# A change to a kernel

A Trainium2 kernel in Tile. Each change is traced through the code before it is run; then its result is given, and at the end why.

## The inputs

From the reference program:

~~~python
D_MODEL = 1024
BATCH = 1
SEQ = 1024
DEPTH = 2
N_A = DEPTH // 2
N_B = DEPTH - N_A
HEAD_DIM = 64
MIX_WIDTH = D_MODEL
MEM_HEADS = 4
MEM_WIDTH = MEM_HEADS * HEAD_DIM
MEM_LEN = 256
CONV_CH = MIX_WIDTH - MEM_WIDTH
CONV_K = 3
NSA_HEADS = CONV_CH // HEAD_DIM
NSA_KV_GROUPS = 2
NSA_HPG = NSA_HEADS // NSA_KV_GROUPS
N_BRANCH = 3
NSA_Q_WIDTH = NSA_HEADS * HEAD_DIM
NSA_GATE_WIDTH = NSA_HEADS * N_BRANCH
CMP_LEN = 32
CMP_STRIDE = 16
CMP_HIDDEN = 256
SEL_BLOCK = 64
SEL_TOPK = 16
N_LOCAL_SEL = 2
WINDOW = 512
Q_BLOCK = 128
REL_BUCKETS = 32
REL_MAX_DIST = 1024
FF_DIM = 4 * D_MODEL
EPS = 1e-6
NEG = -1e30
FORCE_SCORE = 1e4
kernel_name = "yoco_shortconv_nsa_hybrid"
_drawn_inputs = setup_inputs
def setup_inputs(seed: int = 0) -> dict:
    key = jax.random.key(seed)
    ks = jax.random.split(key, 22)
    def nrm(k, shape, scale):
        return jax.random.normal(k, shape, jnp.float32) * scale
    def gain(k, shape):
        return 1.0 + 0.1 * jax.random.normal(k, shape, jnp.float32)
    a_in = 3 * CONV_CH + MEM_WIDTH
    b_in = NSA_Q_WIDTH + NSA_GATE_WIDTH + MEM_WIDTH
    return {
        "x": nrm(ks[0], (BATCH, SEQ, D_MODEL), 1.0),
        "mem": nrm(ks[1], (BATCH, MEM_LEN, D_MODEL), 1.0),
        "mix_norm": gain(ks[2], (DEPTH, D_MODEL)),
        "a_w_in": nrm(ks[3], (N_A, D_MODEL, a_in), D_MODEL ** -0.5),
        "a_conv_w": nrm(ks[4], (N_A, CONV_K, CONV_CH), CONV_K ** -0.5),
        "b_w_in": nrm(ks[5], (N_B, D_MODEL, b_in), D_MODEL ** -0.5),
        "b_q_gain": gain(ks[6], (N_B, HEAD_DIM)),
        "kv_norm": gain(ks[7], (D_MODEL,)),
        "w_kv_shared": nrm(ks[8], (D_MODEL, 6 * NSA_KV_GROUPS * HEAD_DIM), D_MODEL ** -0.5),
        "k_gain": gain(ks[9], (N_BRANCH, HEAD_DIM)),
        "cmp_pos": nrm(ks[10], (2, CMP_LEN, HEAD_DIM), 0.1),
        "cmp_w1": nrm(ks[11], (2, CMP_LEN * HEAD_DIM, CMP_HIDDEN), (CMP_LEN * HEAD_DIM) ** -0.5),
        "cmp_w2": nrm(ks[12], (2, CMP_HIDDEN, HEAD_DIM), CMP_HIDDEN ** -0.5),
        "rel_bias": nrm(ks[13], (REL_BUCKETS, NSA_HEADS), 0.5),
        "mem_norm": gain(ks[14], (D_MODEL,)),
        "mem_w_kv": nrm(ks[15], (DEPTH, D_MODEL, 2 * MEM_WIDTH), D_MODEL ** -0.5),
        "mem_q_gain": gain(ks[16], (DEPTH, HEAD_DIM)),
        "mem_k_gain": gain(ks[17], (DEPTH, HEAD_DIM)),
        "w_out": nrm(ks[18], (DEPTH, MIX_WIDTH, D_MODEL), MIX_WIDTH ** -0.5),
        "mlp_norm": gain(ks[19], (DEPTH, D_MODEL)),
        "w_up": nrm(ks[20], (DEPTH, D_MODEL, FF_DIM), D_MODEL ** -0.5),
        "w_down": nrm(ks[21], (DEPTH, FF_DIM, D_MODEL), FF_DIM ** -0.5),
    }
def setup_inputs(seed=0):
    import zlib
    import numpy as np
    out = dict(_drawn_inputs(seed))
    spreads = {}
    factors = {'b_q_gain': 8.0,
     'kv_norm': 3.485,
     'k_gain': 8.0,
     'cmp_pos': 3.876,
     'mem_norm': 7.456,
     'mem_q_gain': 8.0,
     'mem_k_gain': 8.0}
    for name, (base, spread) in spreads.items():
        noise = np.random.default_rng([zlib.crc32(name.encode()), seed]).standard_normal(out[name].shape)
        drawn = base * np.exp(spread * noise) if base else spread * noise
        out[name] = __import__('jax').numpy.asarray(drawn.astype(out[name].dtype))
    for name, factor in factors.items():
        out[name] = (out[name] * factor).astype(out[name].dtype)
    return out
~~~

## The kernel

This version passes the check below. Parts that the changes do not touch are left out, as marked.

~~~python
import heapq
import math
from contextlib import ExitStack
import concourse.bass as bass
import concourse.tile as tile
from concourse import mybir
from concourse._compat import with_exitstack
F32 = mybir.dt.float32
F32R = mybir.dt.float32r
AF = mybir.ActivationFunctionType
# ... lines 11 to 22 stand in the diff
CH = 512
KT = D // 128
HD = 64
EPS = 1e-6
# ... lines 27 to 30 left out
NY = 127
XC = 16 * NY
WP = XA + XB
# ... lines 34 to 36 left out
C_MIXG, C_MLPG, C_KVG, C_MEMG = 0, 16, 32, 40
# ... lines 38 to 41 left out
def f(ap):
    return ap.bitcast(F32)
# ... lines 44 to 46 left out
        self.now = 0.0
        self.held = {e: [] for e in "AVP"}
        self.threads = []
    def pe(self, cost):
        self.now += cost
# ... lines 52 to 54 left out
        for engine, cost in ops:
# ... lines 56 to 66 left out
    def spawn(self, gen):
        th = [gen, 0.0, False]
        self.threads.append(th)
        return th
# ... lines 71 to 99 left out
def mmc(n):
    return (n if n >= 256 else 4 * n) / 2400
def vc(n):
    return 0.07 + n / 960
def ac(n):
    return 0.2 + n / 1200
@with_exitstack
def trunk(ctx: ExitStack, tc: tile.TileContext, a, out):
    nc = tc.nc
    consts = ctx.enter_context(tc.tile_pool(name="consts", bufs=1))
    sb = ctx.enter_context(tc.tile_pool(name="sb", bufs=1))
    psum = ctx.enter_context(tc.tile_pool(name="psum", bufs=1, space=bass.MemoryType.PSUM))
# ... lines 112 to 120 stand in the diff
    DMA.dma_start(prm, a["prm"])
    half = consts.tile([128, 8], F32, name="half")
    V.memset(half, -0.5)
    qg = consts.tile([128, 1], F32, name="qg")
    V.tensor_scalar(qg, prm[:, C_BQG:C_BQG + 1], HD ** -0.5, None, op0=OP.mult)
    mqg = consts.tile([128, 2], F32, name="mqg")
    V.tensor_scalar(mqg, prm[:, C_MQG:C_MQG + 2], HD ** -0.5, None, op0=OP.mult)
    nkg = consts.tile([128, 2], F32, name="nkg")
# ... lines 129 to 131 left out
    nmkg = consts.tile([128, 2], F32, name="nmkg")
# ... lines 133 to 135 left out
    def scratch(name, shape, dt=F32):
        return dram.tile(shape, dt, name=name)
    xsd = [[scratch(f"xsd{c}_{k}", [128, CH]) for k in range(KT)] for c in range(2)]
    yd = [[[scratch(f"yd{l}_{c}_{t}", [128, 2, CH]) for t in range(8)] for c in range(2)]
          for l in range(2)]
    qd = [[scratch(f"qd{c}_{t}", [128, 2, CH]) for t in range(6)] for c in range(2)]
    mqd = [[[scratch(f"mqd{l}_{c}_{t}", [128, 2, CH]) for t in range(2)] for c in range(2)]
           for l in range(2)]
    kd = [scratch(f"kd{b}", [128, 2, S]) for b in range(2)]
    vd = scratch("vd", [S, 4, 128])
# ... lines 146 to 148 left out
    mkd = [[scratch(f"mkd{l}_{t}", [128, 2, 256]) for t in range(2)] for l in range(2)]
    mvd = [scratch(f"mvd{l}", [256, 4, 128]) for l in range(2)]
# ... lines 151 to 153 left out
    iss = Issue()
    chain, spawn = iss.chain, iss.spawn
    def tmp(name="tmp"):
        return sb.tile([128, CH], F32, name=name, tag="tmp", bufs=TM)
    class Banks:
        def __init__(self, tag, n):
            self.tag, self.n, self.free = tag, n, [0.0] * n
        def get(self):
            yield lambda: bool(self.free)
            yield heapq.heappop(self.free)
            return psum.tile([128, 512], F32, name=self.tag, tag=self.tag, bufs=self.n)
        def put(self, t):
            heapq.heappush(self.free, t)
    class Room:
        def __init__(self, tag, n, shape):
            self.tag, self.n, self.shape = tag, n, shape
        def get(self, shape=None, dt=F32, keep=0):
            yield lambda: self.left > keep
            self.left -= 1
            return self.tile(shape, dt)
        def tile(self, shape=None, dt=F32):
            return sb.tile(shape or self.shape, dt, name=self.tag, tag=self.tag, bufs=self.n)
        def put(self, k=1):
            self.left += k
    def room(tag, n, shape):
# ... lines 179 to 185 stand in the diff
    class Flag:
        def __init__(self, t=None):
            self.t = t
        def wait(self):
            yield lambda: self.t is not None
            yield self.t
    def split(src, H, L):
        ACT.activation(H, src, AF.Copy)
        V.tensor_tensor(L, src, f(H), op=OP.subtract)
    def three(ps, wH, wL, xH, xL, start, stop):
        PE.matmul(ps, wH, xH, start=start, stop=False)
        PE.matmul(ps, wH, xL, start=False, stop=False)
        PE.matmul(ps, wL, xH, start=False, stop=stop)
    units, dma_done, split_done = [], {}, {}
# ... lines 200 to 205 stand in the diff
        if n < len(units) and n not in split_done:
            w_dma(n)
# ... lines 208 to 215 stand in the diff
        w_dma(n + WB)
        w_dma(n + WB + 1)
        H, L, t = split_done[n]
        yield t
        return [x.rearrange("p (k c) -> p k c", c=cols) for x in (H, L)]
    class Tiles(list):
        pass
    def dense(n, hs, evac, is_late=False, nk=KT, ntok=CH):
        ps = yield from mm.get()
        for k in range(nk):
            if k % 4 == 0:
                H, L = yield from w_get(n + k // 4)
# ... lines 228 to 236 left out
    def token_r(sq, rhs, nv, scale, at, npart=128, ntok=CH):
        nt = ntok // 128
        yield at
        ps = yield from trb.get()
        for j in range(nt):
            PE.matmul(ps[:, nv * j:nv * (j + 1)], sq[:npart, 128 * j:128 * (j + 1)], rhs[:npart],
                      start=True, stop=True)
        iss.pe(0.05 * nt)
        ms = sb.tile([128, 8], F32, name="ms", tag="ms", bufs=4)
        V.tensor_scalar(ms[:, :nt * nv], ps[:, :nt * nv], scale, EPS, op0=OP.mult, op1=OP.add)
        r = sb.tile([128, 8], F32, name="r", tag="rr", bufs=8)
        POOL.tensor_tensor(r[:, :nt * nv], ms[:, :nt * nv], half[:, :nt * nv], op=OP.pow)
# ... lines 249 to 269 stand in the diff
        acc = (yield from raws.get())[:, 0]
        for k in range(KT):
            x, t = yield from xs(k)
# ... lines 273 to 276 left out
            else:
# ... lines 278 to 280 left out
                t = chain(("A", ac(ntok)), ("V", vc(ntok)))
        getattr(xs, "close", int)()
        yield from row_r(key, acc, t, ntok)
# ... lines 284 to 290 stand in the diff
        trb.put(t)
        R[key] = (rs, t)
    def p_tile(k):
        return (sb.tile([128, CH], F32R, name="pH", tag="pH", bufs=8),
                sb.tile([128, CH], F32R, name="pL", tag="pL", bufs=8))
    def q_tile(k=0):
        return (sb.tile([128, CH], F32R, name="qH", tag="qH", bufs=8),
                sb.tile([128, CH], F32R, name="qL", tag="qL", bufs=8))
    def s_tiles():
        res = []
        for tag, w, bufs in (("ks", 4, 1), ("kw", 4, 1), ("vs", 2, 1), ("vw", 2, 1), ("T", 2, 2), ("T", 2, 2)):
            t = sb.tile([128, w, CH], F32R, name="sh", tag=tag, bufs=bufs)
            res += [t[:, i] for i in range(w)]
        return lambda k: (res[2 * k], res[2 * k + 1])
    def late_norm(key, xs, g0, tiles):
        hs = Hs[key]
# ... lines 307 to 309 left out
        for k in range(KT):
# ... lines 311 to 314 left out
            H, L = tiles(k)
# ... lines 316 to 320 left out
            else:
# ... lines 322 to 324 left out
                t = chain(("A", ac(CH)), ("V", vc(CH)))
        yield from row_r(key, acc, t)
    def late(gen):
# ... lines 328 to 334 stand in the diff
        yield t
        for k in range(KT):
            x, t = yield from xs(k)
            yield t
            h = tmp("h")
            V.scalar_tensor_tensor(h[:, :ntok], x, prm[:, g0 + k:g0 + k + 1], rs[:, :ntok],
                                   op0=OP.mult, op1=OP.mult)
            H, L = tiles(k)
# ... lines 343 to 372 stand in the diff
        raw, q = rq[:, 0], rq[:, 1]
        t = iss.now
        if rkey is not None:
# ... lines 376 to 379 left out
        o = sb.tile([128, 2, CH], F32R, name="hn", tag="hn", bufs=1)
# ... lines 381 to 383 left out
        t0 = chain(("A", ac(CH)), at=t)
        t = chain(("A", ac(CH)), ("V", vc(CH)), at=t)
        def rest():
            r, t1 = yield from token_r(q, ind2, 2, 1.0 / HD, t0)
            raws.put()
            rqt = sb.tile([128, 16], F32, name="rq", tag="rq", bufs=4)
            POOL.tensor_copy(rqt[:, :8], r)
            POOL.tensor_scalar(rqt[:, 8:], r, -1.0, None, op0=OP.mult)
            RQ[key] = rqt
            done.t = max(chain(("P", 0.4), at=t1), t + 2.5)
        spawn(rest())
        return t
    def v_rows(ps, dst):
        vt = sb.tile([128, 4, 128], F32R, name="vt", tag="tmp", bufs=TM)
        src = ps.rearrange("p (h d) -> p h d", d=64)
        ACT.activation(vt[:, :, :64], src, AF.Copy)
        V.tensor_tensor(vt[:, :, 64:], src, f(vt)[:, :, :64], op=OP.subtract)
        DMA.dma_start(dst, f(vt))
        return chain(("A", ac(256)), ("V", vc(256)))
    def bias_setup():
# ... lines 404 to 427 left out
        for i in range(8):
            src = rvd[:, WP:WP + XC].rearrange("h (b y) -> b h y", y=NY)
# ... lines 430 to 437 left out
    def mem_norm():
        xs = sb.tile([128, KT, 256], F32, name="memx", tag="ks", bufs=1)
        DMA.dma_start(xs, a["memT"])
        t0 = iss.now + 8
        def src(k):
            yield t0
            return xs[:, k], 0.0
        hH = sb.tile([128, KT, 256], F32R, name="memH", tag="kw", bufs=1)
# ... lines 446 to 473 stand in the diff
        t0 = chain(("A", ac(256)))
        pvb.put(t0)
        mv = sb.tile([128, 256], F32, name="mv", tag="mv", bufs=2)
# ... lines 477 to 480 left out
        def rest():
            yield t0 + 2.5
            for (c0, c1), hf in parts:
                lo = 64 * hf
                POOL.tensor_tensor(mv[lo:lo + 64, :w], ev[lo:lo + 64, c0:c1], mv[lo:lo + 64, :w], op=OP.add)
            yield chain(("P", 1.0))
            evs.put()
            p0, p1 = 64 * parts[0][1], 64 * parts[-1][1] + 64
            o = sb.tile([128, 2, 256], F32R, name="yo", tag="tmp", bufs=TM)
            split(mv[p0:p1, :w], o[p0:p1, 0, :w], o[p0:p1, 1, :w])
            DMA.dma_start(dst[p0:p1], f(o)[p0:p1, :, :w])
            done.t = chain(("A", ac(w)), ("V", vc(w))) + 2.5
        spawn(rest())
    def pt_split(ps, np_, n):
        H = sb.tile([128, 512], F32R, name="ptH", tag="ptH", bufs=PT)
        L = sb.tile([128, 512], F32R, name="ptL", tag="ptL", bufs=PT)
# ... lines 497 to 501 left out
        q = sb.tile([128, 2, CH], F32R, name="qs", tag="qs", bufs=2)
# ... lines 503 to 516 left out
    def mem_attn(l, c, waits, dones):
# ... lines 518 to 520 left out
        qs = [load_q(mqd[l][c][t]) for t in range(2)]
# ... lines 522 to 539 left out
        rq = RQ[l, c, t][:, :].rearrange("p (s j h) -> p s j h", s=2, h=2)[:, :, 2 * jp:2 * jp + 2, hf]
# ... lines 541 to 544 left out
        t1 = chain(("V", 0.7), ("A", 1.2))
# ... lines 546 to 550 left out
        before = stage2[0]
        done = Flag()
# ... lines 553 to 574 left out
    gates = {}
# ... lines 576 to 580 left out
        nck, nt = 32 * (c + 1), CH * (c + 1)
# ... lines 582 to 590 left out
        nck, nt = 32 * (c + 1), CH * (c + 1)
# ... lines 592 to 599 left out
        ts = []
# ... lines 601 to 611 left out
    def nsa_first(c, t, il, q, ts, ks, hf, st):
# ... lines 613 to 621 left out
        T = ts[hf]
# ... lines 623 to 679 left out
        for x, x0, x1, br in ((ss, nck, nck + nk, 1), (sw, 0, nw, 2), (ss, 0, nck, 0)):
# ... lines 681 to 693 left out
        groups = [keys[b:b + 2] for b in range(0, len(keys), 2)]
# ... lines 695 to 727 left out
    def nsa(c, waits, dones):
# ... lines 729 to 754 left out
    X, Qs = {}, {}
# ... lines 756 to 782 left out
        xs.close = sss.put
# ... lines 784 to 798 left out
        xs.close = sws.put
# ... lines 800 to 802 left out
        def evac(ps):
            s = yield from sss.get()
            conv_sb["s"] = s
            g = s[:, :CH]
            conv_sb["c"] = g
            if c:
                ACT.activation(g, ps, AF.Copy)
                return chain(("A", ac(CH)))
            V.tensor_tensor(g, ps, conv_sb["r2"], op=OP.mult)
            return chain(("V", vc(CH)))
# ... lines 813 to 833 left out
    def a_gate_b(c, t, n):
        def evac(ps):
            y = conv_sb["y"]
            V.tensor_tensor(y, ps, y, op=OP.mult)
            free = chain(("V", vc(CH)))
            H, L = q_tile()
            split(y, H, L)
            Qs[c][t] = (H, L, chain(("A", ac(CH)), ("V", vc(CH)), at=free))
# ... lines 842 to 849 stand in the diff
            ps.append((yield from mm.get()))
        hs = Hs["a", 0]
        for k in range(KT):
# ... lines 853 to 863 left out
    def y_load(l, c, ts, waits):
# ... lines 865 to 872 left out
        def evac(ps):
            yield lambda: len(X[c]) > t
            x = X[c][t][0]
            V.tensor_tensor(x, ps, x, op=OP.add)
            X[c][t][1] = chain(("V", vc(CH)))
            X[c][t][2] += 1
            return X[c][t][1]
# ... lines 880 to 906 left out
    def down_unit(c, t, last, n):
        def evac(ps):
            x = X[c][t][0]
            V.tensor_tensor(x, ps, x, op=OP.add)
            X[c][t][1] = chain(("V", vc(CH)))
            X[c][t][2] += 1
            if last is not None:
                DMA.dma_start(last(t), x)
            return X[c][t][1]
        yield from dense(n, As, evac)
    def u_unit(kvi, c, done, n):
        def evac(ps):
            t = tmp("u")
            ACT.activation(t, ps, AF.Copy)
            DMA.dma_start(ud[kvi][:, CH * c:CH * c + CH], t)
# ... lines 922 to 958 stand in the diff
        if kvi:
            yield lambda: (0, c) in through
        yield iss.now + 2
        nb = 31 + c
        t0 = 0 if c == 0 else 496
        n = 16 * (nb + 1)
        Ut = yield from sss.get([128, 2, 528])
        for g in range(2):
            DMA.dma_start(Ut[0:64, g, :n], ud[kvi][64 * g:64 * g + 64, t0:t0 + n])
# ... lines 968 to 975 stand in the diff
                o = F[:, 8 * hi:8 * hi + 8, g, :]
# ... lines 977 to 990 stand in the diff
        ps = hid[kvi, c]
        for k in range(4):
# ... lines 993 to 1000 stand in the diff
            spawn(cmp_end(kvi, c, ps, flag))
# ... lines 1002 to 1035 stand in the diff
            t1 = chain(("A", 0.3))
            lgb.put(t1)
            V.tensor_tensor(kc[:, 1, :nr], kc[:, 0, :nr], kc[:, 0, :nr], op=OP.mult)
            yield chain(("V", 0.2), at=t1)
            p1 = yield from trb.get()
            PE.matmul(p1[:nr, 0:1], kc[:, 1, :nr], ones[:64], start=True, stop=True)
            ms = sb.tile([128, 8], F32, name="ms", tag="ms", bufs=4)
            V.tensor_scalar(ms[:nr, 0:1], p1[:nr, 0:1], 1.0 / HD, EPS, op0=OP.mult, op1=OP.add)
            r = sb.tile([128, 8], F32, name="r", tag="rr", bufs=8)
            POOL.tensor_tensor(r[:nr, 0:1], ms[:nr, 0:1], half[:nr, 0:1], op=OP.pow)
            t1 = chain(("V", 0.1))
            trb.put(t1)
            yield chain(("P", 0.6), at=t1)
            rb = yield from trb.get()
            PE.transpose(rb[:64, :nr], r[:nr, 0:1].to_broadcast([nr, 64]), ident[:nr, :nr])
# ... lines 1051 to 1055 left out
            o = sb.tile([64, 2, 64], F32R, name="kco", tag="hn", bufs=1)
            split(kn[:, :nr], o[:, 0, :nr], o[:, 1, :nr])
            for i in range(2):
# ... lines 1059 to 1065 stand in the diff
            lgb.put(chain(("A", 0.3), ("V", 0.2)))
            for g in range(2):
                DMA.dma_start(vcd[g, b0:b0 + nb, :], f(o)[nb * g:nb * g + nb, :])
        flag.t = iss.now + 4
    plan = []
    def unit(lst, fn, *args, w=()):
        lst.append((fn, args, w))
    def start(lst, fn, *args):
        def go():
            gen = fn(*args)
            spawn(gen)
            yield 0
        lst.append((go, (), ()))
    def wait(lst, flags):
# ... lines 1080 to 1083 left out
    def do(lst, fn):
        def go():
            fn()
            yield 0
        lst.append((go, (), ()))
    def conv_units(m, c, t):
        w = a["a_w"]
        unit(m, a_gate_c, c, t, w=[w[2 + 3 * t]])
        unit(m, a_u, c, t, w=[w[3 + 3 * t]])
        unit(m, a_gate_b, c, t, w=[w[4 + 3 * t]])
# ... lines 1094 to 1120 left out
    def mlp_units(c, l):
        m = []
        for b in range(4):
# ... lines 1124 to 1126 left out
            if b == 3:
                last = (lambda t: xsd[c][t]) if l == 0 else (lambda t: out[c, t])
            for t in range(8):
                unit(m, down_unit, c, t, last, w=[a["wd"][l, b, t]])
# ... lines 1131 to 1143 stand in the diff
        yield from x_norm(("b", c), resident(c, 5))
        normed.add(c)
    def kv_scale(c):
        yield from x_scale(("kv", c), reload(lambda k: xsd[c][k]), ("b", c), C_KVG, s_tiles())
    def kvb_units(c, flags):
        m = []
        w = a["kv_w"]
        us = [Flag(), Flag()]
# ... lines 1152 to 1185 stand in the diff
        yield from nsa(c, [], dones)
        for d in list(dones):
            yield from d.wait()
# ... lines 1189 to 1192 left out
    X[0] = []
    def begin():
        for k in range(KT):
# ... lines 1196 to 1201 stand in the diff
            yield from late_norm(("a", 0), xs, C_MIXG, p_tile)
            r2 = sb.tile([128, CH], F32, name="r2", tag="vw", bufs=1)
            V.tensor_tensor(r2, R["a", 0][0], R["a", 0][0], op=OP.mult)
# ... lines 1205 to 1209 left out
        yield lambda: c in p_free
        yield from x_scale(("a", c), xs, ("a", c), C_MIXG, p_tile)
    do(plan, begin)
# ... lines 1213 to 1223 stand in the diff
        for x in list(box):
            yield from x.wait()
    def ya(c):
        yield from after(8, fy[c])
        yield from y_load(0, c, [6, 7], [])
    def fresh(lst, c):
# ... lines 1230 to 1237 stand in the diff
    plan += m[8:-16]
    start(plan, a_norm, 1, again(lambda k: a["xT"][1, k]))
    plan += m[-16:-8]
# ... lines 1241 to 1248 stand in the diff
        yield from ya(1)
        yield from kv_scale(0)
# ... lines 1251 to 1286 left out
    items = []
    for fn, args, w in plan:
# ... lines 1289 to 1301 stand in the diff
    g = {k: np.asarray(v) for k, v in i.items()}
    def tiles(w):
        k, n = w.shape
        return w.reshape(k // 128, 128, n // 128, 128).transpose(2, 1, 0, 3).reshape(n // 128, 128, -1)
    def rows(w):
        k, n = w.shape
        return w.reshape(-1, 4, 128, n).transpose(0, 2, 1, 3).reshape(-1, 128, 4 * n)
    d = {}
    d["xT"] = g["x"][0].reshape(2, CH, KT, 128).transpose(0, 2, 3, 1)
    d["memT"] = g["mem"][0].reshape(256, KT, 128).transpose(2, 1, 0)
    w = tiles(g["a_w_in"][0])
    order = [18, 19]
# ... lines 1314 to 1327 stand in the diff
                        for l in range(2)])
    d["cw1"] = np.stack([rows(g["cmp_w1"][j]) for j in range(2)])
    d["cw2"] = g["cmp_w2"].reshape(2, 2, 128, 64).transpose(0, 2, 1, 3)
# ... lines 1331 to 1356 left out
    oh = np.zeros((33, NRV), np.float32)
    bucket = np.searchsorted(np.array(BUCKET_START), np.maximum(dist, 0), side="right") - 1
    oh[bucket[ok], np.nonzero(ok)[0]] = -1.0
    oh[32, ~ok] = BIG
    d["onehot"] = oh
    d["ident"] = np.eye(128, dtype=np.float32)
    i2 = np.zeros((128, 2), np.float32)
    i2[:64, 0] = 1.0
    i2[64:, 1] = 1.0
    d["ind2"] = i2
    return {k: np.ascontiguousarray(d[k]) for k in _DEV}
# ... lines 1368 to 1386 left out
~~~

## The check

Each version is built for the chip and then run in the instruction-level simulator with its race detector on. The run must end, and the outputs must be finite and agree with the reference within bounds. A version can fail by a data race, a semaphore race, a deadlock, NaN or inf, wrong values, a read of memory that it has not written, or a refusal by the build. The simulator fills memory that was never written with NaN and refuses most reads of bytes that still belong to an earlier tile. Tile gives a tile its slot at its first write; tiles of one tag take their slots in the order in which the code first writes them, while other ready work may be reordered; a deadlock over slots is found when the kernel is built.

## Change 1, to the kernel above

~~~diff
--- before.py
+++ after.py
@@ -11,12 +11,16 @@
 OP = mybir.AluOpType
 AX = mybir.AxisListType
 S, D, FF = 1024, 1024, 4096
-LGM = 0.3
+LGM = 0.0
 EXP = 0
 AHEAD = 2
-WACT = 2
-P2 = [(8, 0), (0, 4)]
-P3 = [(8, 0), (0, 5), (1, 3), (1, 3), (1, 3), (1, 3), (1, 3), (1, 3), (1, 3)]
+WACT = 0
+MB = 0
+MK = 2
+PACE = 2.5
+P2 = [8, 0, 1, 2, 1, 1, 1, 1, 1, 1, 1, 1, 1, 1]
+P3 = [8, 0, 0, 1, 0, 1, 0, 0, 1, 0, 0, 1, 0, 0]
+ORDER = 'uUKccccMddddQq', 'uUKccccMddddQq'
 TM = 3
 NTAIL = 4
 SS, SW, PT, MMB, LG, TR, WB = 4, 4, 2, 3, 2, 2, 3
@@ -112,9 +116,7 @@
     dram = ctx.enter_context(tc.tile_pool(name="dram", bufs=1, space=bass.MemoryType.DRAM))
     V, ACT, POOL, PE, DMA, LD = nc.vector, nc.scalar, nc.gpsimd, nc.tensor, nc.sync, nc.gpsimd
     ident = consts.tile([128, 128], F32, name="ident")
-    DMA.dma_start(ident, a["ident"])
     ind2 = consts.tile([128, 2], F32, name="ind2")
-    DMA.dma_start(ind2, a["ind2"])
     ones = consts.tile([128, 1], F32, name="ones")
     V.memset(ones, 1.0)
     prm = consts.tile([128, NPRM], F32, name="prm")
@@ -179,7 +181,7 @@
         r = Room(tag, n, shape)
         r.left = n
         return r
-    raws, rws = room("raw", 2, [128, 2, CH]), room("rw", 1, [128, CH])
+    raws = room("raw", 2, [128, 2, CH])
     sss, sws = room("ss", SS, [128, 1088]), room("sw", SW, [128, 640])
     evs = room("ev", 2, [128, 256])
     mm, lgb, trb, pvb = Banks("mm", MMB), Banks("lg", LG), Banks("tr", TR), Banks("pv", 1)
@@ -200,6 +202,7 @@
     def w_dma(n):
         if n < len(units) and n not in dma_done:
             t = sb.tile([128, 512], F32, name="wraw", tag="wraw", bufs=WB)
+            t = t[:, :units[n].shape[1]]
             DMA.dma_start(t, units[n])
             dma_done[n] = (t, iss.now + 3.5)
     def w_split(n):
@@ -208,8 +211,10 @@
             H = sb.tile([128, 512], F32R, name="wH", tag="wH", bufs=WB)
             L = sb.tile([128, 512], F32R, name="wL", tag="wL", bufs=WB)
             raw, t = dma_done[n]
+            w = raw.shape[1]
+            H, L = H[:, :w], L[:, :w]
             split(raw, H, L)
-            split_done[n] = (H, L, chain(("A", ac(CH)), ("V", vc(CH)), at=t))
+            split_done[n] = (H, L, chain(("A", ac(w)), ("V", vc(w)), at=t))
     def w_get(n, cols=128):
         for i in range(n, n + WB):
             w_split(i)
@@ -249,21 +254,13 @@
         t = chain(("V", 0.1))
         trb.put(t)
         return r, chain(("P", 0.4 + 0.17 * nt * nv), at=t)
-    def bcast_r(r, nv, at, ntok=CH):
+    def bcast_r(r, at, ntok=CH):
         nt = ntok // 128
         yield at
-        if nv > 1:
-            w = yield from rws.get()
-            [V, POOL][EXP].tensor_copy(w[:, :ntok].rearrange("p (n d) -> p n d", d=128 // nv),
-                          r[:, :nt * nv, None].to_broadcast([128, nt * nv, 128 // nv]))
-            yield chain(("P", 0.2 + ntok / 1100)) if EXP else chain(("V", 0.1 + ntok / 1500))
         ps = yield from trb.get()
         for j in range(nt):
-            src = w[:, 128 * j:128 * (j + 1)] if nv > 1 else r[:, j:j + 1].to_broadcast([128, 128])
-            PE.transpose(ps[:, 128 * j:128 * (j + 1)], src, ident)
+            PE.transpose(ps[:, 128 * j:128 * (j + 1)], r[:, j:j + 1].to_broadcast([128, 128]), ident)
         iss.pe(0.109 * nt)
-        if nv > 1:
-            rws.put()
         return ps
     R, Hs = {}, {}
     def x_norm(key, xs, ntok=CH):
@@ -284,7 +281,7 @@
     def row_r(key, acc, t, ntok=CH):
         r, t = yield from token_r(acc, ones, 1, 1.0 / D, t, ntok=ntok)
         raws.put()
-        ps = yield from bcast_r(r, 1, t, ntok)
+        ps = yield from bcast_r(r, t, ntok)
         rs = sb.tile([128, CH], F32, name="rs", tag="rs", bufs=2)
         ACT.activation(rs[:, :ntok], ps[:, :ntok], AF.Copy)
         t = chain(("A", ac(ntok)))
@@ -328,7 +325,7 @@
         def go():
             mm.put((yield from gen))
         spawn(go())
-    def x_scale(key, xs, rkey, g0, tiles, ntok=CH):
+    def x_scale(key, xs, rkey, g0, tiles, ntok=CH, pace=0.6):
         hs = Hs[key]
         yield lambda: rkey in R
         rs, t = R.pop(rkey) if rkey[0] != "b" else R[rkey]
@@ -343,30 +340,8 @@
             split(h[:, :ntok], H[:, :ntok], L[:, :ntok])
             t = chain(("V", vc(ntok)), ("A", ac(ntok)), ("V", vc(ntok)))
             hs.append((H[:, :ntok], L[:, :ntok], t))
-            yield iss.now + 0.6
+            yield iss.now + pace
         getattr(xs, "close", int)()
-    def head_norm(ps, gcol, dst, done, ntok=CH):
-        rq = yield from raws.get()
-        raw, q = rq[:, 0], rq[:, 1]
-        ACT.activation(raw[:, :ntok], ps[:, :ntok], AF.Copy)
-        free = chain(("A", ac(ntok)))
-        ACT.activation(q[:, :ntok], raw[:, :ntok], AF.Square)
-        t0 = chain(("A", ac(ntok)), at=free)
-        def rest():
-            r, t = yield from token_r(q, ind2, 2, 1.0 / HD, t0, ntok=ntok)
-            rb = yield from bcast_r(r, 2, t, ntok)
-            n = tmp("hn")
-            V.scalar_tensor_tensor(n[:, :ntok], raw[:, :ntok], gcol, rb[:, :ntok],
-                                   op0=OP.mult, op1=OP.mult)
-            raws.put()
-            t = chain(("V", vc(ntok)))
-            trb.put(t)
-            o = sb.tile([128, 2, CH], F32R, name="hn", tag="hn", bufs=1)
-            split(n[:, :ntok], o[:, 0, :ntok], o[:, 1, :ntok])
-            DMA.dma_start(dst, f(o)[:, :, :ntok])
-            done.t = chain(("A", ac(ntok)), ("V", vc(ntok)), at=t) + 2.5
-        spawn(rest())
-        return free
     RQ = {}
     def gain_only(ps, gcol, dst, key, done, rkey):
         rq = yield from raws.get()
@@ -446,28 +421,93 @@
         hL = [sb.tile([128, 4, 256], F32R, name="memL", tag="T", bufs=2) for _ in range(2)]
         yield from x_norm(("mem",), src, 256)
         yield from x_scale("mem", src, ("mem",), C_MEMG, lambda k: (hH[:, k], hL[k // 4][:, k % 4]), 256)
-    def mem_k(l, t, done, n):
-        yield from dense(n, Hs["mem"], lambda ps: head_norm(ps, nmkg[:, l:l + 1], mkd[l][t], done, 256),
-                         ntok=256)
-    def rows_units(hs, j0, dst, done, n0, n1):
+    FOUR = (mm, mm, lgb, lgb)
+    MEMB = [(lgb, lgb), (mm, lgb), (mm, mm)][MB]
+    def wide(hs, cols, evac, n, banks):
+        kp = 512 // cols
         ps = []
-        for j in range(2):
-            ps.append((yield from mm.get())[:, :256])
-        for i in range(4):
-            H, L = yield from w_get((n0, n0 + 1, n1, n1 + 1)[i], 256)
-            for kk in range(2):
-                k = 2 * i + kk
-                yield lambda: len(hs) > k
-                yield hs[k][2]
-                for j in range(2):
-                    xH, xL = (x[:, 128 * (j0 + j):128 * (j0 + j) + 128] for x in hs[k][:2])
-                    three(ps[j], xH, xL, H[:, kk], L[:, kk], k == 0, k == KT - 1)
-                    iss.pe(3 * mmc(256))
-                    yield 0
-        for j in range(2):
-            t = v_rows(ps[j], dst(j0 + j))
-            mm.put(t)
-        done.t = t + 2.5
+        for b in banks:
+            ps.append((yield from b.get())[:, :cols])
+        for k in range(KT):
+            if k % kp == 0:
+                H, L = yield from w_get(n + k // kp, cols)
+            yield lambda: len(hs) > k
+            yield hs[k][2]
+            for j in range(len(ps)):
+                xH, xL = (x[:, 128 * j:128 * j + 128] for x in hs[k][:2])
+                three(ps[j], xH, xL, H[:, k % kp], L[:, k % kp], k == 0, k == KT - 1)
+                iss.pe(3 * mmc(cols))
+                yield 0
+        spawn(evac(ps, banks))
+    def heads(ps, banks, nh, gains, dsts, dones, more=None, rkey=None):
+        w, nt = 64 * nh, 128 * len(ps)
+        per, nb = 1024 // w, 8 // nh
+        rw = []
+        for _ in range(-(-len(ps) // per)):
+            rw.append((yield from raws.get()).rearrange("p a b -> p (a b)"))
+        xs = [rw[j // per][:, j % per * w:j % per * w + w] for j in range(len(ps))]
+        for j in range(len(ps)):
+            ACT.activation(xs[j], ps[j][:, :w], AF.Copy)
+            t = chain(("A", ac(w)))
+            banks[j].put(max(t, more(j)) if more else t)
+        rs, rt, ts = [], [], []
+        for j in range(len(ps)):
+            if j % nb == 0:
+                ms = sb.tile([128, 8], F32, name="ms", tag="ms", bufs=4)
+                r = sb.tile([128, 8], F32, name="r", tag="rr", bufs=8)
+                rt.append(r)
+                q = sb.tile([128, CH], F32, name="sq", tag=("rw", "tmp")[j // nb % 2], bufs=(1, TM)[j // nb % 2])
+            o = j % nb * nh
+            ACT.activation(q[:, 64 * o:64 * o + w], xs[j], AF.Square)
+            rs.append(r[:, o:o + nh])
+            if j % nb == nb - 1:
+                n = nb * nh
+                V.tensor_reduce(ms[:, :n], q[:, :64 * n].rearrange("p (h d) -> p h d", d=64), axis=AX.X, op=OP.add)
+                t = chain(("A", nb * ac(w)), ("V", vc(64 * n)))
+                V.tensor_scalar(ms[:, :n], ms[:, :n], 1.0 / HD, EPS, op0=OP.mult, op1=OP.add)
+                POOL.tensor_tensor(r[:, :n], ms[:, :n], half[:, :n], op=OP.pow)
+                t = chain(("V", 0.1), ("P", 0.4 + 0.17 * n), at=t)
+                ts += [t] * nb
+        if rkey is None:
+            for j in range(len(ps)):
+                yield ts[j]
+                x = xs[j].rearrange("p (h d) -> p h d", d=64)
+                V.tensor_tensor(x, x, rs[j][:, :, None].to_broadcast([128, nh, 64]), op=OP.mult)
+                t = chain(("V", vc(w)))
+        else:
+            for i in range(nh // 2):
+                rqt = sb.tile([128, 16], F32, name="rq", tag="rq", bufs=4)
+                for j in range(0, len(ps), nb):
+                    src = rt[j // nb].rearrange("p (j h) -> p j h", h=nh)[:, :, 2 * i:2 * i + 2]
+                    for s, v in enumerate((1.0, -1.0)):
+                        POOL.tensor_scalar(rqt[:, 8 * s + 2 * j:8 * s + 2 * (j + nb)].rearrange("p (j h) -> p j h", h=2),
+                                           src, v, None, op0=OP.mult)
+                RQ[rkey + (i,)] = rqt
+        yield t
+        for i in range(nh // 2):
+            tr = yield from trb.get()
+            for j in range(len(ps)):
+                PE.transpose(tr[:, 128 * j:128 * j + 128], xs[j][:, 128 * i:128 * i + 128], ident)
+            iss.pe(0.109 * len(ps))
+            o = sb.tile([128, 2, CH], F32R, name="hn", tag="hn", bufs=1)
+            o, tr = o[:, :, :nt], tr[:, :nt]
+            ACT.activation(o[:, 0], tr, AF.Copy, scale=gains[i])
+            V.scalar_tensor_tensor(o[:, 1], tr, gains[i], f(o)[:, 0], op0=OP.mult, op1=OP.subtract)
+            t1 = chain(("A", ac(nt)), ("V", vc(nt)))
+            trb.put(t1)
+            yield t1
+            DMA.dma_start(dsts[i], f(o))
+            dones[i].t = max(t, t1) + 2.5
+        raws.put(len(rw))
+    def memkv_unit(l, dones, n):
+        def evac(ps, banks):
+            done = dones[2]
+            def more(j):
+                t = v_rows(ps[j][:, 256:], mvd[l][128 * j:128 * j + 128])
+                done.t = t + 2.5
+                return t
+            yield from heads(ps, banks, 4, [nmkg[:, l:l + 1]] * 2, mkd[l], dones, more)
+        yield from wide(Hs["mem"], 512, evac, n, MEMB)
     def finish(pv, parts, dst, done):
         ev = yield from evs.get()
         ACT.activation(ev, pv[:, :256], AF.Copy)
@@ -842,8 +882,9 @@
             sss.put()
             return free
         yield from dense(n, Hs["a", c], evac)
-    def qmem(key, l, c, t, done, n):
-        yield from dense(n, Hs[key], lambda ps: gain_only(ps, mqg[:, l:l + 1], mqd[l][c][t], (l, c, t), done, None))
+    def qmem_wide(dones, n):
+        yield from wide(Hs["a", 1], 256, lambda ps, banks: heads(
+            ps, banks, 4, [mqg[:, 0:1]] * 2, mqd[0][1], dones, None, (0, 1)), n, FOUR)
     def qmem_pair(*ns):
         ps = []
         for t in range(2):
@@ -922,37 +963,35 @@
             done.t = chain(("A", ac(CH)))
             return done.t
         yield from dense(n, Hs["kv", c], evac)
-    def k_unit(br, c, done, n):
-        yield from dense(n, Hs["kv", c],
-                         lambda ps: head_norm(ps, nkg[:, br:br + 1], kd[br][:, :, CH * c:CH * c + CH], done))
-    def v_units(c, j0, done, n0, n1):
-        yield from rows_units(Hs["kv", c], j0, lambda j: vd[CH * c + 128 * j:CH * c + 128 * j + 128], done, n0, n1)
-    def q_unit(c, t, done, n):
-        yield from dense(n, Hs["b", c], lambda ps: head_norm(ps, qg[:, 0:1], qd[c][t], done))
-    def gate_unit(c, done, n):
-        def evac(ps):
-            z = (yield from raws.get())[:, 0]
-            ACT.activation(z[:64], ps[:64], AF.Copy)
-            free = chain(("A", ac(CH)))
-            def rest():
-                yield free
-                tr = yield from trb.get()
-                for j in range(4):
-                    PE.transpose(tr[:, 36 * j:36 * j + 36], z[:36, 128 * j:128 * j + 128], ident[:36, :36])
-                iss.pe(0.2)
-                raws.put()
-                g = consts.tile([128, 4, 36], F32, name=f"gate{c}")
-                gf = g.rearrange("p a b -> p (a b)")
-                ACT.activation(gf, tr[:, :144], AF.Exp, scale=-1.0)
-                t = chain(("A", ac(144)))
-                trb.put(t)
-                V.tensor_scalar(gf, gf, 1.0, None, op0=OP.add)
-                V.reciprocal(gf, gf)
-                gates[c] = g
-                done.t = chain(("V", 1.2), at=t)
-            spawn(rest())
-            return free
-        yield from dense(n, Hs["b", c], evac)
+    def kv_unit(c, dones, n):
+        def evac(ps, banks):
+            done = dones[2]
+            def more(j):
+                t = v_rows(ps[j][:, 256:], vd[CH * c + 128 * j:CH * c + 128 * j + 128])
+                done.t = t + 2.5
+                return t
+            yield from heads(ps, banks, 4, [nkg[:, b:b + 1] for b in range(2)],
+                             [kd[b][:, :, CH * c:CH * c + CH] for b in range(2)], dones, more)
+        yield from wide(Hs["kv", c], 512, evac, n, FOUR)
+    def q_unit(c, i, dones, n):
+        yield from wide(Hs["b", c], 384, lambda ps, banks: heads(
+            ps, banks, 6, [qg] * 3, [qd[c][3 * i + t] for t in range(3)], dones), n, FOUR)
+    def memgate_unit(c, dones, n):
+        def evac(ps, banks):
+            g = consts.tile([128, 4, 36], F32, name=f"gate{c}")
+            gf = g.rearrange("p a b -> p (a b)")
+            def more(j):
+                ACT.activation(g[:, j], ps[j][:, 256:], AF.Exp, scale=-1.0)
+                t = chain(("A", ac(36)))
+                if j == 3:
+                    V.tensor_scalar(gf, gf, 1.0, None, op0=OP.add)
+                    V.reciprocal(gf, gf)
+                    gates[c] = g
+                    dones[2].t = chain(("V", 1.2), at=t)
+                return t
+            yield from heads(ps, banks, 4, [mqg[:, 1:2]] * 2, [mqd[1][c][t] for t in range(2)], dones,
+                             more, (1, c))
+        yield from wide(Hs["b", c], 292, evac, n, FOUR)
     FS = {}
     def cmp_start(kvi, c, w):
         yield from w.wait()
@@ -968,8 +1007,7 @@
             DMA.dma_start(Ut[64:128, g, :n - 1], ud[kvi][64 * g:64 * g + 64, t0 + 1:t0 + n])
         yield iss.now + 5
         F = yield from sss.get([128, 16, 2, nb])
-        FH = sb.tile([128, 16, 2 * nb], F32R, name="FH", tag="qs", bufs=2)
-        FL = sb.tile([128, 16, 2 * nb], F32R, name="FL", tag="qs", bufs=2)
+        FT = [sb.tile([128, 8, 128], F32R, name="FT", tag="qs", bufs=2) for _ in range(2)]
         for g in range(2):
             uv = Ut[:, g, :16 * (nb + 1)].rearrange("p (c k t) -> p k t c", k=8, t=2)
             for hi in range(2):
@@ -977,14 +1015,18 @@
                 i0 = uv[:, :, 0, hi:hi + nb]
                 pos = prm[:, C_POS + 16 * kvi + 8 * hi:C_POS + 16 * kvi + 8 * hi + 8]
                 V.tensor_tensor(o, i0, pos[:, :, None].to_broadcast([128, 8, nb]), op=OP.add)
-        split(F.rearrange("p k g c -> p k (g c)"), FH, FL)
+        for i in range(2):
+            src = F[:, 8 * i:8 * i + 8].rearrange("p k g c -> p k (g c)")
+            split(src, FT[i][:, :, :2 * nb], FT[i][:, :, 64:64 + 2 * nb])
+            if 2 * nb < 64:
+                ACT.activation(FT[i][:, :, 2 * nb:64], src[:, :, 2 * nb - 64:], AF.Copy)
         sss.put(2)
-        FS[kvi, c] = (FH, FL, chain(("V", 1.4), ("A", 1.1), ("V", 1.2)))
+        FS[kvi, c] = (FT, chain(("V", 1.4), ("A", 1.5), ("V", 1.2)))
     hid, through = {}, set()
     def cmp_unit(kvi, c, j, flag, n):
-        nr = 2 * (31 + c)
+        m = 64 + 2 * (31 + c)
         yield lambda: (kvi, c) in FS
-        FH, FL, t = FS[kvi, c]
+        FT, t = FS[kvi, c]
         yield t
         if j == 0:
             hid[kvi, c] = yield from pvb.get()
@@ -993,8 +1035,10 @@
             kk = 4 * j + k
             if k % 2 == 0:
                 H, L = yield from w_get(n + k // 2, 256)
-            three(ps[:nr, :256], FH[:, kk], FL[:, kk], H[:, k % 2], L[:, k % 2], kk == 0, kk == 15)
-            iss.pe(3 * mmc(256))
+            for i, x in enumerate((H, L)):
+                PE.matmul(ps[:m, :256], FT[kk // 8][:, kk % 8, :m], x[:, k % 2],
+                          start=(kk == 0 and i == 0), stop=(kk == 15 and i == 1))
+            iss.pe(2 * mmc(256))
             yield 0
         if j == 3:
             through.add((kvi, c))
@@ -1002,34 +1046,40 @@
     def cmp_end(kvi, c, ps, flag):
         nb = 31 + c
         nr = 2 * nb
-        ps = ps[:nr, :256]
+        m = 64 + nr
         w2 = sb.tile([128, 2, 64], F32, name="w2", tag="ptL", bufs=PT)
         DMA.dma_start(w2, a["cw2"][kvi])
-        x = sb.tile([128, 256], F32, name="gx", tag="ptH", bufs=PT)[:nr]
-        ACT.activation(x, ps, AF.Copy)
-        pvb.put(chain(("A", ac(256))))
-        t = sb.tile([128, 256], F32, name="gt", tag="ptL", bufs=PT)[:nr]
-        V.tensor_tensor(t, x, x, op=OP.mult)
+        x = sb.tile([128, 256], F32, name="gx", tag="ptH", bufs=PT)
+        ACT.activation(x[:m], ps[:m, :256], AF.Copy)
+        t1 = chain(("A", ac(256)))
+        pvb.put(t1)
+        yield t1
+        tr = yield from trb.get()
+        for j in range(2):
+            for i in range(2):
+                rows = slice(64 * i, 64 * i + nr)
+                PE.matmul(tr[:, 64 * j:64 * j + nr], x[rows, 128 * j:128 * j + 128], ident[rows, rows],
+                          start=(i == 0), stop=(i == 1))
+        iss.pe(0.5)
+        def half_tile(name, tag, bufs):
+            return sb.tile([128, 2, 64], F32, name=name, tag=tag, bufs=bufs)[:, :, :nr]
+        y = half_tile("gy", "ptH", PT)
+        ACT.activation(y, tr[:, :128].rearrange("p (k r) -> p k r", k=2)[:, :, :nr], AF.Copy)
+        trb.put(chain(("A", 0.4)))
+        t = half_tile("gt", "ptL", PT)
+        V.tensor_tensor(t, y, y, op=OP.mult)
         V.tensor_scalar(t, t, 0.044715, 1.0, op0=OP.mult, op1=OP.add)
-        V.tensor_tensor(t, t, x, op=OP.mult)
+        V.tensor_tensor(t, t, y, op=OP.mult)
         ACT.activation(t, t, AF.Tanh, scale=math.sqrt(2.0 / math.pi))
         V.tensor_scalar(t, t, 0.5, 0.5, op0=OP.mult, op1=OP.add)
-        V.tensor_tensor(t, t, x, op=OP.mult)
-        yield chain(("V", 1.0), ("A", 0.5), ("V", 0.6))
-        tr = yield from trb.get()
-        for j in range(2):
-            PE.transpose(tr[:, 64 * j:64 * j + nr], t[:, 128 * j:128 * j + 128], ident[:nr, :nr])
-        iss.pe(0.2)
-        hT = sb.tile([128, 2, 64], F32, name="hT", tag="mv", bufs=2)
-        ACT.activation(hT[:, :, :nr], tr[:, :128].rearrange("p (k r) -> p k r", k=2)[:, :, :nr], AF.Copy)
-        t1 = chain(("A", 0.4))
-        trb.put(t1)
-        yield t1
+        hT = half_tile("hT", "mv", 2)
+        V.tensor_tensor(hT, t, y, op=OP.mult)
+        yield chain(("A", 0.4), ("V", 0.7), ("A", 0.4), ("V", 0.4))
         b0 = 31 * c
         po = yield from lgb.get()
         if kvi == 0:
             for j in range(2):
-                PE.matmul(po[:64, :nr], w2[:, j], hT[:, j, :nr], start=(j == 0), stop=(j == 1))
+                PE.matmul(po[:64, :nr], w2[:, j], hT[:, j], start=(j == 0), stop=(j == 1))
             iss.pe(0.3)
             kc = yield from evs.get([64, 2, 64])
             ACT.activation(kc[:, 0, :nr], po[:64, :nr], AF.Copy)
@@ -1059,7 +1109,7 @@
                 DMA.dma_start(kcd[:, i, :, b0:b0 + nb], f(o)[:, i, :nr].rearrange("p (g c) -> p g c", g=2))
         else:
             for j in range(2):
-                PE.matmul(po[:nr, :64], hT[:, j, :nr], w2[:, j], start=(j == 0), stop=(j == 1))
+                PE.matmul(po[:nr, :64], hT[:, j], w2[:, j], start=(j == 0), stop=(j == 1))
             iss.pe(0.3)
             o = sb.tile([64, 128], F32R, name="vco", tag="hn", bufs=1)
             split(po[:nr, :64], o[:nr, :64], o[:nr, 64:])
@@ -1131,13 +1181,9 @@
         return m
     def memkv_units(l, flags):
         m = []
-        w, v = a["mk_w"][l], a["mv_w"][l]
-        for t in range(2):
-            flags.append(Flag())
-            unit(m, mem_k, l, t, flags[-1], w=[w[t]])
-        flags.append(Flag())
-        unit(m, lambda done, n0, n1: rows_units(Hs["mem"], 0, lambda j: mvd[l][128 * j:128 * j + 128], done, n0, n1),
-             flags[-1], w=[v[0], v[1]])
+        fl = [Flag(), Flag(), Flag()]
+        flags += fl
+        unit(m, memkv_unit, l, fl, w=[(a["mkv_w"][l], 512)])
         return m
     normed = set()
     def b_norm(c):
@@ -1152,34 +1198,35 @@
         def flag():
             flags.append(Flag())
             return flags[-1]
-        for i in range(2):
-            unit(m, u_unit, i, c, us[i], w=[w[i]])
-            start(m, cmp_start, i, c, us[i])
-        for br in range(2):
-            unit(m, k_unit, br, c, flag(), w=[w[2 + br]])
-        for j0 in (0, 2):
-            unit(m, v_units, c, j0, flag(), w=[a["kvv_w"][0], a["kvv_w"][1]])
-        do(m, lambda: spawn(x_scale(("b", c), reload(lambda k: xsd[c][k]), ("b", c), C_MIXG + 8, s_tiles())))
         fl = [flag(), flag()]
-        for j in range(4):
-            unit(m, cmp_unit, 0, c, j, fl[0], w=[a["cw1"][0, j]])
-        w = a["b_w"]
-        unit(m, gate_unit, c, flag(), w=[w[6]])
-        for t in range(2):
-            unit(m, qmem, ("b", c), 1, c, t, flag(), w=[w[7 + t]])
-        for j in range(4):
-            unit(m, cmp_unit, 1, c, j, fl[1], w=[a["cw1"][1, j]])
-        for t in range(6):
-            unit(m, q_unit, c, t, flag(), w=[w[t]])
+        js = [0, 0]
+        for ch in ORDER[c]:
+            g = []
+            if ch in "uU":
+                i = "uU".index(ch)
+                unit(g, u_unit, i, c, us[i], w=[w[i]])
+                start(g, cmp_start, i, c, us[i])
+            elif ch == "K":
+                unit(g, kv_unit, c, [flag(), flag(), flag()], w=[(a["kvt_w"], 512)])
+            elif ch in "cd":
+                i = "cd".index(ch)
+                unit(g, cmp_unit, i, c, js[i], fl[i], w=[a["cw1"][i, js[i]]])
+                js[i] += 1
+            elif ch == "M":
+                unit(g, memgate_unit, c, [flag(), flag(), flag()], w=[(a["bm_w"], 292)])
+            else:
+                i = "Qq".index(ch)
+                unit(g, q_unit, c, i, [flag(), flag(), flag()], w=[(a["bq_w"][i], 384)])
+            m.append(g)
+            if len(m) == 3:
+                do(g, lambda: spawn(x_scale(("b", c), reload(lambda k: xsd[c][k]), ("b", c), C_MIXG + 8,
+                                            s_tiles(), pace=PACE)))
         return m
-    def weave(m, s, order):
+    def weave(m, groups, gaps):
         res = []
-        for i, j in order:
-            res += m[:i] + s[:j]
-            del m[:i], s[:j]
-        while s:
-            res += m[:1] + s[:1]
-            del m[:1], s[:1]
+        for n, g in zip(gaps, groups):
+            res += m[:n] + g
+            del m[:n]
         return res
     def attention(c, waits, dones):
         yield from mem_attn(1, c, waits, dones)
@@ -1196,6 +1243,8 @@
             X[0].append(x_tile(a["xT"][0, k]))
             if k < WB:
                 w_dma(k)
+        DMA.dma_start(ident, a["ident"])
+        DMA.dma_start(ind2, a["ind2"])
     p_free = set()
     def a_norm(c, xs):
         if c == 0:
@@ -1213,11 +1262,11 @@
     start(plan, a_norm, 0, resident(0))
     fmq, fmk, fy = {0: [Flag(), Flag()], 1: [Flag(), Flag()]}, {0: [], 1: []}, {0: [], 1: []}
     unit(plan, qmem_pair, w=[a["a_w"][t][:, 512 * i:512 * i + 512] for i in range(2) for t in range(2)])
-    for t in range(2):
+    for t in range(MK):
         conv_units(plan, 0, t)
     plan += memkv_units(0, fmk[0])
     start(plan, mem_attn, 0, 0, fmq[0] + fmk[0], fy[0])
-    for t in range(2, 6):
+    for t in range(MK, 6):
         conv_units(plan, 0, t)
     def after(n, box):
         yield lambda: len(box) >= n
@@ -1230,8 +1279,8 @@
         do(lst, lambda: X.__setitem__(c, []))
     start(plan, ya, 0)
     start(plan, m_norm, 0, 0)
+    plan += memkv_units(1, fmk[1])
     plan += out_units(0, 0, x_here)
-    plan += memkv_units(1, fmk[1])
     m = mlp_units(0, 0)
     plan += m[:8]
     start(plan, bias_setup)
@@ -1241,8 +1290,7 @@
     do(plan, lambda: p_free.add(1))
     start(plan, b_norm, 0)
     plan += m[-8:]
-    for t in range(2):
-        unit(plan, qmem, ("a", 1), 0, 1, t, fmq[1][t], w=[a["a_w"][t]])
+    unit(plan, qmem_wide, fmq[1], w=[(a["am_w"], 512)])
     start(plan, mem_attn, 0, 1, fmq[1] + fmk[0], fy[1])
     fkv, fat = {0: [], 1: []}, {0: [], 1: []}
     def kv0():
@@ -1289,13 +1337,14 @@
         ns = []
         for x in w:
             ns.append(len(units))
-            units += [x[:, i:i + 512] for i in range(0, x.shape[1], 512)]
+            x, step = x if isinstance(x, tuple) else (x, 512)
+            units += [x[:, i:i + step] for i in range(0, x.shape[1], step)]
         items.append((fn, args + tuple(ns)))
     def main():
         for fn, args in items:
             yield from fn(*args)
     iss.run(main())
-_DEV = ["xT", "memT", "a_w", "b_w", "kv_w", "kvv_w", "mk_w", "mv_w", "wo", "wu", "wd", "cw1", "cw2",
+_DEV = ["xT", "memT", "a_w", "am_w", "bq_w", "bm_w", "kv_w", "kvt_w", "mkv_w", "wo", "wu", "wd", "cw1", "cw2",
         "prm", "table", "onehot", "ident", "ind2"]
 def _layout(i):
     import numpy as np
@@ -1314,14 +1363,16 @@
     for t in range(6):
         order += [6 + t, 12 + t, t]
     d["a_w"] = w[order]
+    def cols(w):
+        return w.reshape(KT, 128, -1).transpose(1, 0, 2).reshape(128, -1)
+    d["am_w"] = cols(g["a_w_in"][0][:, 18 * 128:])
     w = g["b_w_in"][0]
-    gate = np.concatenate([w[:, 768:804], np.zeros((D, 92), w.dtype)], 1)
-    d["b_w"] = tiles(np.concatenate([w[:, :768], gate, w[:, 804:]], 1))
+    d["bq_w"] = np.stack([cols(w[:, 384 * t:384 * t + 384]) for t in range(2)])
+    d["bm_w"] = cols(np.concatenate([w[:, 804:], w[:, 768:804]], 1))
     w = g["w_kv_shared"]
-    d["kv_w"] = tiles(np.concatenate([w[:, 0:384], w[:, 512:640]], 1))
-    d["kvv_w"] = rows(np.concatenate([w[:, 384:512], w[:, 640:768]], 1))
-    d["mk_w"] = np.stack([tiles(g["mem_w_kv"][l][:, :256]) for l in range(2)])
-    d["mv_w"] = np.stack([rows(g["mem_w_kv"][l][:, 256:]) for l in range(2)])
+    d["kv_w"] = tiles(w[:, :256])
+    d["kvt_w"] = cols(np.concatenate([w[:, 256:384], w[:, 512:640], w[:, 384:512], w[:, 640:768]], 1))
+    d["mkv_w"] = np.stack([cols(g["mem_w_kv"][l]) for l in range(2)])
     d["wo"] = np.stack([tiles(g["w_out"][l]) for l in range(2)])
     d["wu"] = np.stack([tiles(g["w_up"][l]) for l in range(2)])
     d["wd"] = np.stack([np.stack([tiles(g["w_down"][l][1024 * b:1024 * b + 1024]) for b in range(4)])
~~~

### Trace

1. Hunks in order.
- Constants: `LGM`, `WACT`, new `MB = 0`, `MK = 2`, `PACE`, `P2`/`P3` as gap lists, `ORDER`.
- The DMAs of `ident` and `ind2` move into `begin`.
- Room `rws` (tag "rw") is removed.
- `w_dma`/`w_split` narrow `wraw`, `wH`, `wL` to the unit width.
- `bcast_r` loses `nv`; `x_scale` gains `pace`; `head_norm` is removed.
- New `wide`, `heads`, `memkv_unit`: banks mm, lg, tr; tags raw, ms, rr, rw, tmp, rq, hn.
- `qmem_wide`, `kv_unit`, `q_unit`, `memgate_unit` replace the dense units.
- `cmp_start`: `FT` [128, 8, 128] twice in tag "qs".
- `cmp_unit`: two matmuls per k, `m = 64 + 2*(31+c)` output partitions in pv.
- `cmp_end`: two accumulating identity matmuls per j into `tr`; GELU on [128, 2, nr].
- Plan: `memkv_units`, `kvb_units` groups, `weave`, order of `memkv_units(1)`, units with a step.
- Host layouts `am_w`, `bq_w`, `bm_w`, `kvt_w`, `mkv_w`.

2. `ident`/`ind2`. `do(plan, begin)` precedes `start(plan, a_norm, 0, ...)`, so both DMAs are traced before `token_r` and `bcast_r` run from `a_norm`. Readers in the omitted lines cannot be checked.

3. Unit widths. `cols` gives [128, 8*n]. `am_w`: 2560 − 2304 = 256 columns, 2048 wide, step 512, 4 units; `kp = 2`, `n + k // 2` covers 4. `bq_w`: 3072/384 = 8 units, `kp = 1`. `bm_w`: 256 + 36 = 292, 8 units, `kp = 512 // 292 = 1`. `kvt_w`, `mkv_w`: 8 units of 512. `rearrange(c=cols)` divides each width. Every read stays inside the narrowed, written `raw`.

4. Layouts. `kvt_w` holds columns 256:384, 512:640 (keys, old `w[2]`, `w[3]`) and then 384:512, 640:768 (old `kvv_w`). `heads` takes `[:, :256]`, `v_rows` takes `[:, 256:]`. This matches the old split. In `bm_w` the gate sits at 256:292, and `g[:, j]` is [128, 36], tokens on partitions as the old transpose delivered.

5. `heads` indices. nh = 4, four banks: `w = 256`, `per = 4`, `nb = 2`, one raw tile of 1024; `q[:, 64*o : 64*o+256]` with o = 0, 4 fills 512; reduce n = 8 fills `ms`. nh = 6: `w = 384`, `per = 2`, `nb = 1`, two raw tiles, n = 6, `rs[j] = r[:, 0:6]` written by the pow. Two banks (mem): one group, `nt = 256`, matching `mkd` [128, 2, 256]. `rqt`: j = 0, 2 and s = 0, 1 write columns 0:4, 4:8, 8:12, 12:16, layout (s j h) as `mem_attn` reads; GpSimd touches SBUF only. Key `rkey + (i,)` equals the old `(l, c, t)`. `scalar_tensor_tensor` has one PSUM tensor input. The four transposes into `tr` are single writes on disjoint columns.

6. Slots of raw. `q_unit` takes both raw slots one after the other. Could two threads each hold one? Other users take one slot and return it without a second `get`; two `q_unit` evacuations could interleave only between the two gets, where one yield on `self.left > keep` stands. A stall there is possible and not shown. PSUM tags are unchanged: 3 + 2 + 2 + 1 = 8 banks. Tag "rw" stays [128, CH], bufs 1; `FT` is 4096 bytes, the size of `qs` [128, 2, 512].

7. `FT`, c = 0: nb = 31. H fills columns 0:62, L fills 64:126, columns 62:64 get `src[:, :, -2:]`, finite. `m = 126`, so `FT[..., :126]` is all written. c = 1: 0:64 and 64:128, `m = 128`. `ps` rows 0:nr hold FH·W, rows 64:64+nr hold FL·W, with W = H + L. Group flags: start at kk = 0, i = 0; stop at kk = 15, i = 1. `x[:m]` copies only written rows.

8. `cmp_end` values. j = 0: i = 0, `x[0:62, 0:128]` with `ident[0:62, 0:62]`, start, into `tr[:, 0:62]`; i = 1, `x[64:126, 0:128]` with `ident[64:126, 64:126]`, accumulating. j = 1 starts again in the same bank after group 0 has stopped; clearing the bits leaves columns 0:62 intact and nothing adds to them later. The sum is (FH + FL)·W transposed, and the GELU is elementwise, so `hT` is right if the writes are ordered.

9. Are those writes ordered? The operands of i = 0 start at partition 0 with 62 or 64 rows; those of i = 1 start at partition 64. The Trainium skill, "TensorE: Matmul & The Clock Gate", states that the row tile follows the start partition of the operands and that matmuls in distinct row groups run concurrently, starting a few ns apart. So i = 0 is row tile 0 and i = 1 is row tile 64.
Both write `tr[:, 64*j : 64*j+nr]`, all 128 partitions, one bank, the same columns. The Trainium skill, "PSUM — Partial Sum Buffer", states that different row tiles must not access one bank at the same time, that software has to synchronise them, and that such a pair raises the collision error at four or more fp32 columns; here there are 62 or 64.
Does a line separate them? The four `PE.matmul` calls are consecutive in the double loop, with no yield and no other instruction. Tile gives two TensorE instructions on one tile queue order only, and in-order start and finish does not exclude overlap between row tiles. All four use the single tile `tr`. The removed block used `PE.transpose` with `t` and `ident[:nr, :nr]`, all at partition 0, one row tile. The conflict is new and occurs in every `cmp_end`, first at kvi = 0, c = 0, in the pairs (j0 i0, j0 i1), (j0 i1, j1 i0), (j1 i0, j1 i1).

10. Tags in `cmp_end`: `x` and `y` fill "ptH" (2), `w2` and `t` fill "ptL" (2), `hT` takes "mv". `x` is released after the matmuls, `y` and `t` after `hT`, `w2` after the `po` matmuls. Concurrent `pt_split` users are in omitted lines; a slot cycle is not shown.

11. Plan. `ORDER` has 14 letters; `P2` and `P3` have 14 gaps, so `zip` drops no group. P2 sums to 21, P3 to 12. Whether the caller appends the rest of `m` lies in omitted lines. `len(m) == 3` spawns `x_scale(("b", c))` after "K", and `wide` waits on `len(hs) > k`. `FOUR` holds two mm and both lg banks until `heads` returns them after its copies.

12. Weighing. Shapes, layouts, written bytes and accumulation flags close. A stall over raw, lg or the pt tags is possible and would appear at build, but no printed line forces it. The unordered writes from row tiles 0 and 64 into one `tr` bank happen on every schedule and rank first. The forecast is a PSUM bank conflict reported as a data race in `cmp_end`; a refusal of the same pair at build is the next most likely outcome.

Verdict before the run: it fails with a data race (chance of passing: 17 in 100).

### Result

The version failed with a data race.

~~~text
PsumBankConflict: PSUM bank conflict (core 0): PE WRITE(tr_7565) and the earlier PE WRITE(tr_7565) both use PSUM bank 3, partitions 0-31, and nothing orders them: the earlier instruction is PE instruction #3631 and engine PE is only synchronized with PE instructions through #3626. PSUM collision: two Tensor Engine matmuls from different row tiles (stationary operands at SBUF partitions 0 and 64, tiling mode 64x128) write the same PSUM bank quadrant (partitions 0-127 and 0-127) without ordering. The PE array runs different row tiles of one tiling mode concurrently; on trn2 this is NRT error 1004 (PSUM_COLLISION) at 4 or more fp32 columns per matmul and silently wrong sums at 1-2 columns.
Prior Instruction I-7566 :  PE Matmult wait:S[Activation_49]>=690 out=[dt.float32@tr_7565_set:[[512, 128], [1, 62]]] in=[dt.float32@ident_66_set:[[128, 62], [1, 62]], dt.float32@gx_7556_set:[[256, 62], [1, 128]]] start_tensor_calc=True stop_tensor_calc=False tile_size=(64, 128) tile_position=(0, 0) 
Current Instruction I-7567 :  PE Matmult out=[dt.float32@tr_7565_set:[[512, 128], [1, 62]]] in=[dt.float32@ident_66_set+8256:[[128, 62], [1, 62]], dt.float32@gx_7556_set+16384:[[256, 62], [1, 128]]] start_tensor_calc=False stop_tensor_calc=True tile_size=(64, 128) tile_position=(64, 0) 
~~~

## Trying a fix

Step 9 found this fault: `tr_7565` is `tr` of `cmp_end`, and I-7566 and I-7567 are its i = 0 and i = 1 matmuls at tile positions (0, 0) and (64, 0). A repair must keep all four matmuls in one row tile.

~~~diff
--- before.py
+++ after.py
@@ -1058,6 +1058,5 @@
         for j in range(2):
             for i in range(2):
-                rows = slice(64 * i, 64 * i + nr)
-                PE.matmul(tr[:, 64 * j:64 * j + nr], x[rows, 128 * j:128 * j + 128], ident[rows, rows],
+                PE.matmul(tr[:, 64 * j:64 * j + nr], x[:m, 128 * j:128 * j + 128], ident[:m, 64 * i:64 * i + nr],
                           start=(i == 0), stop=(i == 1))
         iss.pe(0.5)
~~~

Both operands now start at partition 0 with 126 or 128 rows, so every write to `tr` comes from row tile 0 and queue order suffices. Columns `64 * i` onward of `ident` still select rows `64 * i` onward of `x`. Rows 62 and 63 at c = 0 are finite because `FT` is padded, and meet zeros. No tile or slot is added. The remaining risk is a later fault that this one hid. Chance of passing: 85 in 100.

The patched version passed the check.

The pass confirms that with both operands starting at partition 0 the order is accepted and the values agree; the patched version was not run on a chip. It cures the fault and gives up the overlap of the two row tiles. "A repair must keep all four matmuls in one row tile" is too strong: separate PSUM tiles per row tile, with the two halves added after they are copied out, or a wait between the writes, would also do.

## Why change 1 failed

The deciding rule is in the Trainium skill, "PSUM — Partial Sum Buffer": different row tiles must not write one bank at the same time, and software has to synchronise them. Being one accumulation group supplies no such order. The same error is to be expected on a chip (not run on one). Before the change, the transposes on these lines all started at partition 0.

The trace in hindsight. Step 9 decided it, and steps 7 and 8 on padding and accumulation hold with the pass. The runs settle the doubts of steps 6, 10 and 12: the build neither deadlocked over raw, lg or the pt tags nor refused the pair, and the patched version leaves those tags unchanged. Steps 2, 10 and 11 rested partly on left-out lines and said so; step 6 left the raw stall unproven.

To carry over. When a change adds matmuls whose operands are sliced from different start partitions (here 0 and 64), check whether they write the same PSUM bank and quadrant with only TensorE queue order between them; being one accumulation group does not order row tiles.
